# A change to a kernel

A Trainium2 kernel in raw Bass. Each change is traced through the code before it is run; then its result is given, and at the end why.

## The inputs

From the reference program:

~~~python
D_MODEL = 1024
BATCH = 1
SEQ = 1024
DEPTH = 2
DEC_BATCH = 8
DEC_SEQ = 1
PAST_LEN = 256
PAGE_SIZE = 128
N_EVEN = (DEPTH + 1) // 2
N_ODD = DEPTH // 2
MIX_WIDTH = D_MODEL
A_WIDTH = MIX_WIDTH // 2
A_GROUPS = 4
A_GROUP_DIM = A_WIDTH // A_GROUPS
A_CHUNK = 128
B_HEADS = 4
B_HEAD_DIM = (MIX_WIDTH // 2) // B_HEADS
B_WIDTH = B_HEADS * B_HEAD_DIM
B_CONV = 4
B_CHUNK = 64
C_HEADS = 8
C_HEAD_DIM = MIX_WIDTH // (2 * C_HEADS)
C_VDIM = 2 * C_HEAD_DIM
C_QBLOCK = 128
D_FF = ((8 * D_MODEL // 3 + 127) // 128) * 128
FFN_CONV = 3
EPS = 1e-6
EVEN_IN = 2 * A_WIDTH + 4 * B_WIDTH + 2 * B_HEADS
EVEN_SPLITS = [A_WIDTH, 2 * A_WIDTH, 2 * A_WIDTH + 3 * B_WIDTH, 2 * A_WIDTH + 4 * B_WIDTH, 2 * A_WIDTH + 4 * B_WIDTH + B_HEADS]
ODD_IN = 3 * MIX_WIDTH
kernel_name = "hybrid_gmlp_gdn_diffattn_step"
~~~

The reference program's inputs, by name, type and shape:

~~~text
x_prompt: float32 [1, 1024, 1024]
x_sample: float32 [8, 1, 1024]
cache_k: float32 [1, 20, 128, 8, 2, 64]
cache_v: float32 [1, 20, 128, 8, 128]
page_table: int32 [8, 2]
state_gdn: float32 [1, 8, 4, 128, 128]
state_gdn_conv: float32 [1, 8, 3, 1536]
state_ffn_conv: float32 [2, 8, 2, 2816]
norm_mix_pre: float32 [2, 1024]
norm_mix_post: float32 [2, 1024]
norm_ffn_pre: float32 [2, 1024]
norm_ffn_post: float32 [2, 1024]
w_in_even: float32 [1, 1024, 3080]
a_v_norm: float32 [1, 512]
a_w_s: float32 [1, 4, 128, 128]
a_b_s: float32 [1, 4, 128]
b_conv_w: float32 [1, 4, 1536]
b_a_log: float32 [1, 4]
b_dt_bias: float32 [1, 4]
b_out_norm: float32 [1, 128]
w_out_even: float32 [1, 1024, 1024]
w_in_odd: float32 [1, 1024, 3072]
c_lambda: float32 [1, 4, 64]
c_subln: float32 [1, 128]
w_out_odd: float32 [1, 1024, 1024]
w_ffn_gate: float32 [2, 1024, 2816]
w_ffn_up: float32 [2, 1024, 2816]
w_ffn_conv: float32 [2, 3, 2816]
b_ffn_conv: float32 [2, 2816]
w_ffn_down: float32 [2, 2816, 1024]
~~~

## The kernel

This version passes the check below. Parts that the changes do not touch are left out, as marked.

~~~python
import math
from contextlib import ExitStack
import numpy as np
import concourse.bass as bass
from concourse import mybir
ALU = mybir.AluOpType
ACT = mybir.ActivationFunctionType
F32 = mybir.dt.float32
F32R = mybir.dt.float32r
I32 = mybir.dt.int32
AX_X = mybir.AxisListType.X
P = 128
D = 1024
KD = D // P
PROMPT = 1024
SAMPLES = 8
TOK = PROMPT + SAMPLES
CH = TOK // 3
NCHUNK = PROMPT // P
# ... lines 20 to 22 left out
HEADS_B = 4
# ... lines 24 to 29 left out
C_ID, C_INCL, C_STRICT, C_ONE = 0, 128, 256, 384
# ... lines 31 to 72 left out
        first = C_HEAD + HEAD_COLS * h
        c[:, first], c[:, first + 1], c[:, first + 2] = slopes[h], -slopes[h], 64.0 ** -0.5 / slopes[h]
    return c
class Steps:
    def __init__(self, eng, sem, base=0):
        self.eng, self.sem, self.base, self.n = eng, sem, base, 0
# ... lines 79 to 100 left out
def ones_times(pe, T, r, src, first=True, last=True):
    for c in range(3):
        ins = pe.matmul(T.ps[:, 3 * r + c, 0:CH], T.con[:, C_ONE:C_ONE + P], src[:, c * CH:(c + 1) * CH],
                        start=first, stop=last)
    return ins
def rsqrt_of(act, steps, out, sums, scale, eps_col):
    steps.done(act.activation(out, sums, ACT.Ln, scale=scale, bias=eps_col))
    return act.activation(out, out, ACT.Exp, scale=-0.5)
ROOT_TABLES = "natural_log_exp_and_others"
class TileSquares:
    def __init__(self, sem, T, bufs):
        self.T, self.bufs = T, bufs
        self.squared, self.summed = [sem("squared0"), sem("squared1")], [sem("summed0"), sem("summed1")]
    def scalar(self, act, m, n, r):
        act.wait_ge(self.summed[r], n)
        act.activation(self.bufs[r], one(self.T.acc, m), ACT.Square).then_inc(self.squared[r], 1)
# ... lines 117 to 120 left out
class WeightFeed:
    SLOTS = 4
    def __init__(self, nc, T, name, matrices, column, buf, half):
        sem = lambda n: nc.alloc_semaphore(name + n)
# ... lines 125 to 130 left out
        self.column, self.buf, self.half = column, buf, half
# ... lines 132 to 139 left out
    def hi_half(self, act, j, i):
        act.wait_ge(self.landed[self.buf(j)], 16 * i + 16)
        act.wait_ge(self.made[j], i)
        act.activation(self.slot_h[j], self.source(j), ACT.Copy).then_inc(self.hi[j], 1)
    def lo_half(self, pool, j, i):
        pool.wait_ge(self.hi[j], i + 1)
        pool.tensor_tensor(self.slot_l[j], self.source(j), self.slot_h[j], ALU.subtract).then_inc(self.lo[j], 1)
# ... lines 147 to 181 left out
def stage_project(nc, T, name, source, feed, m_tiles, out_scratch=None, tail=None, conv=None, summed=True):
# ... lines 183 to 185 left out
    PAD = 3
    with ExitStack() as ctx:
        sb = lambda n, s, d=F32: ctx.enter_context(nc.sbuf_tensor(name + n, s, d))
        sem = lambda n: nc.alloc_semaphore(name + n)
# ... lines 190 to 203 left out
        if conv is not None:
# ... lines 205 to 210 left out
            conved, silued, kept = sem("conved"), sem("silued"), sem("kept")
# ... lines 212 to 219 left out
        with nc.Block() as block:
            @block.sync
            def _(sp):
                def store(j, i, convolved, acted):
                    if out_scratch is not None:
                        if convolved:
                            sp.wait_ge(silued, BODY * (i - c0) + j + 1)
                            src = cv[:, j % 2, :]
                        elif acted is not None:
                            sp.wait_ge(activated[j], acted)
                            src = out[:, j % 2, PAD:]
                        else:
                            sp.wait_ge(moved[j], i + 1)
                            src = out[:, j % 2, PAD:]
# ... lines 234 to 264 left out
            def _(pool):
# ... lines 266 to 291 left out
                if tail is not None:
                    pool.wait_ge(hi[0], n_iter + 1)
                    pool.tensor_tensor(slot_l[0], traw, slot_h[0], ALU.subtract).then_inc(lo[0], 1)
            @block.scalar
            def _(act):
# ... lines 297 to 303 left out
                def iteration(i, convolved, after):
                    for j in range(BODY):
# ... lines 306 to 308 left out
                        if convolved:
                            act.wait_ge(conved, BODY * (i - 1 - c0) + j + 1)
                            act.activation(cv[:, j % 2, :], cv[:, j % 2, :], ACT.Silu).then_inc(silued, 1)
# ... lines 312 to 321 left out
                for j in range(BODY):
                    if conv is not None:
                        activate(j, n_iter - 1, conv.AFTER)
                    if tail is not None and j == 0:
                        act.wait_ge(t_in, 32)
                        act.wait_ge(made[0], n_iter)
                        act.activation(slot_h[0], traw, ACT.Copy).then_inc(hi[0], 1)
# ... lines 329 to 413 left out
def stage_out_ffn(nc, T, name, layer, out_feed, x_scratch, rows_of_gain, feed, w_down, w_conv, b_conv, state, out_prompt,
# ... lines 415 to 418 left out
    with ExitStack() as ctx:
        sb = lambda n, s, d=F32: ctx.enter_context(nc.sbuf_tensor(name + n, s, d))
        sem = lambda n: nc.alloc_semaphore(name + n)
# ... lines 422 to 443 left out
        cut = lambda t, k, c: t[:, k, CH * c:CH * c + CH]
# ... lines 445 to 447 left out
        sq = [third(gate[:, 2:2 + TOK], n) for n in range(2)]
# ... lines 449 to 464 left out
        was_scaled, n_hi, n_lo, x_out, act_own = sem("was_scaled"), sem("n_hi"), sem("n_lo"), sem("x_out"), sem("act_own")
# ... lines 466 to 490 left out
        with nc.Block() as block:
            @block.sync
            def _(sp):
# ... lines 494 to 528 left out
                for cols, dst in rows:
                    for first, src in ((0, state[layer].rearrange("b j c -> (b j) c")), (2 * SAMPLES, w_conv),
                                       (2 * SAMPLES + 3, b_conv)):
                        sp.dma_start(dst[first:first + src.shape[0], :], src[:, cols]).then_inc(rows_in, 16)
# ... lines 533 to 555 left out
                for cols, src in rows:
                    sp.dma_start(out_prompt[layer, 0][:, cols], src[0:2, :]).then_inc(out_done, 16)
                    sp.dma_start(out_sample[layer, :, 1, cols], src[2:KEEP, :]).then_inc(out_done, 16)
# ... lines 559 to 594 left out
            def _(act):
                steps = Steps(act, act_own)
                def input_hi(k, c):
                    act.activation(cut(T.hh, k, c), cut(T.acc, k, c), ACT.Copy).then_inc(o_hi, 1)
                def weight_hi(m):
                    act.wait_ge(w_in[m % 4], 16 * (m // 4) + 16)
                    act.activation(w_h[m], w_raw[m % 4], ACT.Copy).then_inc(w_hi, 1)
                def square(c, m):
                    n = KD * c + m
                    if c:
                        act.wait_ge(unit_made, n + 1)
                        act.activation(cut(T.acc, m, c), unit(c, m), ACT.Copy).then_inc(moved, 1)
# ... lines 607 to 615 left out
                    act.activation(dst, cut(T.acc, m, c), ACT.Square).then_inc(squared, 1)
# ... lines 617 to 621 left out
                def square_x(c, k):
# ... lines 623 to 638 left out
                    act.activation(dst, cut(T.acc, k, c), ACT.Square).then_inc(x_squared, 1)
# ... lines 640 to 644 left out
                def next_hi(c, k):
                    act.wait_ge(was_scaled, KD * c + k + 1)
                    act.activation(cut(T.hh, k, c), scaled[k % 2], ACT.Copy).then_inc(n_hi, 1)
                def split(s, g):
                    feed.hi_half(act, s, g)
# ... lines 650 to 652 left out
                def first_gate(c):
# ... lines 654 to 658 left out
                    act.activation(gate[:, 2 + CH * c:2 + CH * c + CH], T.ps[:, c, 0:CH], ACT.Copy).then_inc(
                        first_in if c < 2 else gate_in, 1)
                def tile(t, g):
# ... lines 662 to 664 left out
                    act.activation(chunks(gate[:, 2:2 + TOK]), region(T.ps, 0), ACT.Copy).then_inc(gate_in, 1)
# ... lines 666 to 670 left out
                def split_down(g):
                    act.wait_ge(in_d, 16 * g + 16)
                    act.wait_ge(made_d, KD * g)
                    act.activation(down_h, raw_d, ACT.Copy).then_inc(hi_d, 1)
# ... lines 675 to 697 left out
                def end_square(n):
# ... lines 699 to 708 left out
                    act.activation(dst, cut(T.acc, m, c), ACT.Square).then_inc(squared, 1)
# ... lines 710 to 714 left out
                def end_square_x(c, k):
# ... lines 716 to 727 left out
                    act.activation(dst, cut(T.acc, k, c), ACT.Square).then_inc(x_squared, 1)
# ... lines 729 to 733 left out
                def end_hi(c, k):
                    act.wait_ge(was_scaled, NX + KD * c + k + 1)
                    act.activation(cut(T.hh, k, c), scaled[k % 2], ACT.Copy).then_inc(n_hi, 1)
                def query_hi(m):
# ... lines 738 to 742 left out
                    act.activation(q_h[m], queries.raw[m % 4], ACT.Copy).then_inc(q_hi, 1)
                def move_query(q):
# ... lines 745 to 748 left out
                    act.activation(cut(T.acc, m, c), end_bank(NX + q), ACT.Copy).then_inc(q_moved, 1)
# ... lines 750 to 798 left out
                act.wait_ge(n_lo, NX)
# ... lines 800 to 811 left out
                for b in keep_order:
                    act.activation(end_kept(b), flat[:, 512 * b:min(512 * b + 512, FF)], ACT.Copy).then_inc(keep_moved, 1)
# ... lines 814 to 854 left out
                if closing is not None:
# ... lines 856 to 861 left out
                    for t in (0, 1, 2, 3, 4, 5, 7):
# ... lines 863 to 865 left out
                        act.activation(y[t % 4], y_set(t), ACT.Copy).then_inc(y_moved, 1)
            @block.gpsimd
            def _(pool):
                def split(s, g):
                    feed.lo_half(pool, s, g)
# ... lines 871 to 874 left out
                def group(g, more):
# ... lines 876 to 880 left out
                    pool.tensor_tensor(down_l, raw_d, down_h, ALU.subtract).then_inc(lo_d, 1)
# ... lines 882 to 885 left out
                    elif queries is not None:
                        for m in range(2):
                            pool.wait_ge(q_hi, m + 1)
                            pool.tensor_tensor(q_l[m], queries.raw[m], q_h[m], ALU.subtract).then_inc(q_lo, 1)
# ... lines 890 to 893 left out
            def _(pe):
                def ones(dst, src, first=True, last=True):
# ... lines 896 to 911 left out
                def post_sum(c):
# ... lines 913 to 915 left out
                    ones(post, sum1[c % 2]).then_inc(post_made, 1)
                def second_sum(c):
# ... lines 918 to 920 left out
                    ones(second, sum2).then_inc(second_made, 1)
                def last_sum(k):
# ... lines 923 to 925 left out
                    ones(second, last_sq[k % 4], k == 0, k == KD - 1).then_inc(second_made, 1)
                def first_unit(s, c):
                    pe.wait_ge(lo[s], 1)
                    for k in range(KD):
                        pe.wait_ge(n_lo, KD * c + k + 1)
# ... lines 931 to 970 left out
                def end_sum(c):
# ... lines 972 to 974 left out
                    ones(end_post[c], sum1[c]).then_inc(post_made, 1)
                def end_last(m):
# ... lines 977 to 979 left out
                    ones(end_post[2], end_sq[(2 * KD + m) % 4], m == 0, m == KD - 1).then_inc(post_made, 1)
                def end_first_x(k):
                    pe.wait_ge(x_squared, NX + k + 1)
                    ones(second, x_first[k % 2], k == 0, k == KD - 1).then_inc(second_made, 1)
                def end_sum_x(c):
                    pe.wait_ge(rooted2, 3 + c)
                    pe.wait_ge(x_added, X_ADDS + 7 * c)
                    ones(second, x_sum[c]).then_inc(second_made, 1)
                def query(q):
# ... lines 989 to 997 left out
                    for k in range(KD):
                        if m == 0:
                            pe.wait_ge(n_lo, NX + KD * c + k + 1)
# ... lines 1001 to 1101 left out
            def _(dve):
                def input_lo(k, c):
                    dve.wait_ge(o_hi, (k + 1) if c == 0 else KD + 2 * k + c)
                    dve.tensor_tensor(cut(T.hl, k, c), cut(T.acc, k, c), cut(T.hh, k, c), ALU.subtract).then_inc(o_lo, 1)
                def move(c, m):
# ... lines 1107 to 1110 left out
                    dve.tensor_copy(cut(T.acc, m, c), unit(c, m)).then_inc(moved, 1)
                def add(c, m):
# ... lines 1113 to 1115 left out
                    dve.tensor_tensor(sum1[c % 2], sum1[c % 2], sq[m % 2], ALU.add).then_inc(added, 1)
# ... lines 1117 to 1131 left out
                def scale(c, k):
# ... lines 1133 to 1135 left out
                    if n >= 2:
                        dve.wait_ge(n_lo, n - 1)
# ... lines 1138 to 1140 left out
                def next_lo(c, k):
                    dve.wait_ge(n_hi, KD * c + k + 1)
                    dve.tensor_tensor(cut(T.hl, k, c), scaled[k % 2], cut(T.hh, k, c), ALU.subtract).then_inc(n_lo, 1)
# ... lines 1144 to 1162 left out
                def split(steps, t, g):
                    dve.wait_ge(multiplied, 2 * g + t + 1)
                    steps.done(dve.tensor_copy(ah[:, t, :], conv[:]))
                    dve.tensor_tensor(al[:, t, :], conv[:], ah[:, t, :], ALU.subtract).then_inc(a_ready, 1)
                    dve.wait_ge(a_ready, 2 * g + t + 1)
# ... lines 1168 to 1190 left out
                def weight_lo(m):
                    dve.wait_ge(w_hi, m + 1)
                    dve.tensor_tensor(w_l[m], w_raw[m % 4], w_h[m], ALU.subtract).then_inc(w_lo, 1)
# ... lines 1194 to 1221 left out
                def end_scale(c, k):
# ... lines 1223 to 1226 left out
                    if n >= 2:
                        dve.wait_ge(n_lo, NX + n - 1)
                    dve.scalar_tensor_tensor(out=scaled[k % 2], in0=cut(T.acc, k, c), scalar=T.gain[:, k, 1:2], in1=sum2,
                                             op0=ALU.mult, op1=ALU.mult).then_inc(was_scaled, 1)
                def end_lo(c, k):
                    dve.wait_ge(n_hi, NX + KD * c + k + 1)
                    dve.tensor_tensor(cut(T.hl, k, c), scaled[k % 2], cut(T.hh, k, c), ALU.subtract).then_inc(n_lo, 1)
# ... lines 1234 to 1239 left out
                def query_lo(m):
                    dve.wait_ge(q_hi, m + 1)
                    dve.tensor_tensor(q_l[m], queries.raw[m % 4], q_h[m], ALU.subtract).then_inc(q_lo2, 1)
# ... lines 1243 to 1296 left out
                dve.wait_ge(n_lo, NX)
# ... lines 1298 to 1341 left out
                    dve.wait_ge(y_turned, 9)
                    dve.tensor_copy(ys, T.ps[0:SAMPLES, 6:8, :].rearrange("p b n -> p (b n)")).then_inc(y_moved2, 1)
def open_trunk(nc, ctx):
# ... lines 1345 to 1356 stand in the diff
    def __init__(self, nc, T, name, columns):
        self.ctx, self.nc, self.T, self.name, self.columns = ExitStack(), nc, T, name, columns
    def __enter__(self):
        self.T.wh = self.ctx.enter_context(self.nc.sbuf_tensor(self.name + "wh", [P, self.columns], F32R))
# ... lines 1361 to 1371 stand in the diff
    return made
HOLDERS = []
class split_pair:
    def __init__(self, nc, T, name):
        self.ctx, self.nc, self.T, self.name = ExitStack(), nc, T, name
    def __enter__(self):
        self.T.pair_base = self.nc.sbuf_base
        self.T.hh = self.ctx.enter_context(self.nc.sbuf_tensor(self.name + "hi", [P, KD, TOK], F32R))
        self.T.hl = self.ctx.enter_context(self.nc.sbuf_tensor(self.name + "lo", [P, KD, TOK], F32R))
    def __exit__(self, *exc):
        return self.ctx.__exit__(*exc)
def over(ap, n):
    return ap.unsqueeze(1).to_broadcast([ap.shape[0], n, ap.shape[-1]])
def per_column(ap, w):
    return ap.unsqueeze(2).to_broadcast([ap.shape[0], ap.shape[1], w])
class TileFeed:
    SLOTS = 2
    def __init__(self, nc, T, name, w, tiles, column):
        sem = lambda n: nc.alloc_semaphore(name + n)
# ... lines 1391 to 1393 left out
    def slots(self, nc, ctx, name):
        self.slot_h, self.slot_l = ([ctx.enter_context(nc.sbuf_tensor(f"{name}{n}{b}", [P, KD, P], F32R))[:]
# ... lines 1396 to 1400 left out
    def hi_half(self, act, n, loads):
        act.wait_ge(self.landed[n % 2], 16 * loads)
        act.activation(self.slot_h[n % 2], self.raw[n % 2], ACT.Copy).then_inc(self.hi, 1)
    def lo_half(self, pool, n):
        pool.wait_ge(self.hi, n + 1)
        pool.tensor_tensor(self.slot_l[n % 2], self.raw[n % 2], self.slot_h[n % 2], ALU.subtract).then_inc(self.lo, 1)
E_V, E_U, E_CONV, E_GATES, E_Z, E_TILES = 0, 4, 8, 20, 21, 25
def even_column(n):
    first = ((E_V, 4), (E_U, 0), (E_CONV, 8), (E_GATES, 24), (E_Z, 20))
    start, tile = [f for f in first if f[0] <= n][-1]
    return P * (tile + n - start)
class TokenRows:
    def __init__(self, nc, ctx, T, qkv, pre, gain_rows, x_prompt, x_sample, gains):
        sem = lambda n: nc.alloc_semaphore("tr_" + n)
        self.T, self.x_prompt, self.x_sample, self.gains = T, x_prompt[0], x_sample.rearrange("b s d -> (b s) d"), gains
        lent = qkv[:].rearrange("p m n -> p (m n)")
# ... lines 1417 to 1421 left out
        self.halves = [T.acc[:, 0:4, :], qkv[:, 0:4, :]]
        self.sums = ctx.enter_context(nc.sbuf_tensor("tr_sums", [P, 2, NCHUNK + 1], F32))
        self.ident_in, self.rest_in, self.broadcast, self.small_in = (
            sem(n) for n in "ident_in rest_in broadcast small_in".split())
# ... lines 1426 to 1441 left out
    def sync_small(self, sp):
        sp.dma_start(self.raw[NCHUNK], self.x_sample).then_inc(self.small_in, 16)
        for n, g in enumerate(self.gains):
            sp.dma_start(self.gain_in[2 * n:2 * n + 2, :], g).then_inc(self.small_in, 16)
    def scalar_root(self, act, t):
        n, steps = self.rows(t), Steps(act, self.own, 2 * t)
        total, root = self.sums[0:n, 0, t:t + 1], self.sums[0:n, 1, t:t + 1]
        self.landed(act, t)
        steps.done(act.activation(self.T.sqsum[0:n, 0:D], self.raw[t], ACT.Square, accum_out=total))
        steps.done(act.activation(root, total, ACT.Ln, scale=1.0 / D, bias=self.T.eps[0:n, :]))
        act.activation(root, root, ACT.Exp, scale=-0.5).then_inc(self.rooted, 1)
    def vector_norm(self, dve, t):
# ... lines 1454 to 1459 left out
        dve.scalar_tensor_tensor(out=self.normed[t], in0=self.raw[t], scalar=self.sums[0:n, 1, t:t + 1],
                                 in1=self.gain_rows[0:n, :], op0=ALU.mult, op1=ALU.mult).then_inc(self.norm_done, 1)
    def tensor_raw(self, pe, t):
        self.landed(pe, t)
        for half in range(2):
            if t > 0:
                pe.wait_ge(self.raw_moved[half], t)
            if t == NCHUNK:
                for k in range(KD):
                    src = (self.raw[t], self.gain_in)[half]
                    ins = pe.transpose(self.T.ps[:, 6 + half, 8 * k:8 * k + 8], src[:, P * k:P * k + P], self.T.ident[0:8, 0:8])
            else:
                for k in range(4):
                    ins = pe.transpose(self.T.ps[:, 6 + half, P * k:P * k + P],
                                       self.raw[t][:, P * (4 * half + k):P * (4 * half + k) + P], self.T.ident)
            ins.then_inc(self.raw_turned, 1)
    def tensor_normed(self, pe, t):
        pe.wait_ge(self.norm_done, t + 1)
        n = self.rows(t)
        for half in range(2 if t < NCHUNK else 1):
            if t > 0:
                pe.wait_ge(self.lo, 2 * t - 1 + half)
            for k in range(4 if t < NCHUNK else KD):
                ins = pe.transpose(self.T.ps[:, 4 + half, n * k:n * k + n],
                                   self.normed[t][:, P * (4 * half + k):P * (4 * half + k) + P], self.T.ident[0:n, 0:n])
            ins.then_inc(self.turned, 1)
    def split_view(self, t, half):
        if t == NCHUNK:
            return self.T.ps[:, 4, 0:8 * KD].rearrange("p (k n) -> p k n", n=SAMPLES), slice(0, KD)
        return self.T.ps[:, 4 + half, :].rearrange("p (k n) -> p k n", n=P), slice(4 * half, 4 * half + 4)
    def scalar_split(self, act, t):
        for half in range(2 if t < NCHUNK else 1):
            src, k = self.split_view(t, half)
            act.wait_ge(self.turned, 2 * t + half + 1)
            act.activation(self.T.hh[:, k, self.columns(t)], src, ACT.Copy).then_inc(self.hi, 1)
    def vector_split(self, dve, t):
        for half in range(2 if t < NCHUNK else 1):
            src, k = self.split_view(t, half)
            dve.wait_ge(self.hi, 2 * t + half + 1)
            dve.tensor_tensor(self.T.hl[:, k, self.columns(t)], src, self.T.hh[:, k, self.columns(t)], ALU.subtract
                              ).then_inc(self.lo, 1)
    def vector_raw(self, dve, t):
# ... lines 1502 to 1504 left out
        else:
            for part in range(2):
                src = self.T.ps[:, 6, 32 * part:32 * part + 32].rearrange("p (k n) -> p k n", n=SAMPLES)
                ins = dve.tensor_copy(self.halves[part][:, :, self.columns(t)], src)
        ins.then_inc(self.raw_moved[0], 1)
    def scalar_raw(self, act, t):
        act.wait_ge(self.raw_turned, 2 * t + 2)
        if t < NCHUNK:
            out, src = self.halves[1][:, :, self.columns(t)], self.T.ps[:, 7, :].rearrange("p (k n) -> p k n", n=P)
        else:
            out, src = self.T.gain[:], self.T.ps[:, 7, 0:64].rearrange("p (k n) -> p k n", n=8)
        act.activation(out, src, ACT.Copy).then_inc(self.raw_moved[1], 1)
    def store(self, sp, x_scratch):
        xs = x_scratch.rearrange("(k p) n -> k p n", p=P)
        for half in range(2):
            sp.wait_ge(self.raw_moved[half], NCHUNK + 1)
# ... lines 1521 to 1524 left out
def stage_even(nc, T, tokens, x_scratch, feed, qkv, gates, w_conv, conv_state, conv_prompt, conv_sample, v_gain, w_s, b_s, chunk_v,
               a_log, dt_bias, consts, ready):
    G, M, TAPS, PAD = 4, 3 * HEADS_B, 4, 3
    ROWS, KEEP = 3 * SAMPLES + 4, 3 + SAMPLES
    last_step = E_TILES
    with ExitStack() as ctx:
# ... lines 1531 to 1536 stand in the diff
        rest = 2048 + 3 * TOK
        prm = T.wraw[:, rest:rest + M * ROWS].rearrange("p (t r) -> p t r", r=ROWS)
        last = T.wraw[:, rest + M * ROWS:rest + M * (ROWS + KEEP)].rearrange("p (t r) -> p t r", r=KEEP)
# ... lines 1540 to 1542 left out
        used = [G * TOK]
        lent = qkv[:].rearrange("p m n -> p (m n)")
        def borrow(width):
            first = used[0]
# ... lines 1547 to 1553 stand in the diff
        w00, gain, sm = borrow(G), borrow(G), four(borrow(G * SAMPLES))
        cv, incl = T.sqsum[0:SAMPLES, 0:G * P], T.con[:, C_INCL:C_INCL + P]
        u, v = T.acc[:, 0:G, :], T.acc[:, G:2 * G, :]
        hr = slice(32, 32 + HEADS_B)
# ... lines 1558 to 1563 stand in the diff
        v_squared, v_summed, v_logged, v_rooted, v_normed = (
            sem(n) for n in "v_squared v_summed v_logged v_rooted v_normed".split())
        turned, vt_moved, mixed_made, mix_moved, mix_own = (
            sem(n) for n in "turned vt_moved mixed_made mix_moved mix_own".split())
        cv_turned, cv_moved, cv_out = sem("cv_turned"), sem("cv_moved"), sem("cv_out")
        n_squared, n_summed, n_logged, n_rooted, n_scaled = (
            sem(n) for n in "n_squared n_summed n_logged n_rooted n_scaled".split())
# ... lines 1571 to 1577 left out
        cut = lambda ap, c: ap[:, c * CH:(c + 1) * CH]
        loads = lambda n: n // 2 + 1 + (n % 2 == 0 and n >= E_GATES)
        sums = T.ps[:, 4:7, 0:CH]
# ... lines 1581 to 1586 left out
        with nc.Block() as block:
            @block.sync
            def _(sp):
# ... lines 1590 to 1600 left out
                sp.dma_start(T.con[:, P:512], consts[:, P:512]).then_inc(x.rest_in, 16)
# ... lines 1602 to 1640 left out
            def _(pe):
# ... lines 1642 to 1644 left out
                def times(n, c, k, first, final):
                    for m, (w, h) in enumerate(((feed.slot_h, T.hh), (feed.slot_h, T.hl), (feed.slot_l, T.hh))):
                        ins = pe.matmul(bank(n, c), w[n % 2][:, k, :], cut(h[:, k, :], c),
                                        start=first and m == 0, stop=final and m == 2)
# ... lines 1649 to 1688 left out
                def tile(n):
                    pe.wait_ge(feed.lo, n + 1)
                    for c in range(3):
                        free(n, c)
# ... lines 1693 to 1701 stand in the diff
                        pe.wait_ge(vt_moved, c - 1)
                    for g in range(G):
                        ins = pe.transpose(T.ps[:, 6 + c % 2, P * g:P * g + P], v[:, g, P * c:P * c + P], T.ident)
# ... lines 1705 to 1714 left out
                for n in range(1, E_TILES):
                    if n > 1:
                        tile(n)
                    if n == 1:
                        for half in range(2):
                            pe.wait_ge(x.raw_moved[half], NCHUNK + 1)
                        pe.wait_ge(rows_in, 32)
                        for t in range(M):
                            ins = pe.transpose(T.ps[:, 7, ROWS * t:ROWS * t + ROWS], small_rows[:, P * t:P * t + P],
# ... lines 1724 to 1733 stand in the diff
                        for g in range(G):
                            ins = pe.transpose(T.ps[:, 7, P * g:P * g + P], wn[:, g, :], T.ident)
                        ins.then_inc(w_turned, 1)
# ... lines 1737 to 1746 left out
                            mix(c)
                    for c in (2 * (n - 8), 2 * (n - 8) + 1):
                        if 0 <= c < NCHUNK:
# ... lines 1750 to 1761 stand in the diff
                        for t in range(M):
                            ins = pe.transpose(kept_flat[:, P * t:P * t + P], last[:, t, :], T.ident)
                        ins.then_inc(k_turned, 1)
            @block.scalar
            def _(act):
                def take_unit(n, c):
# ... lines 1768 to 1770 left out
                    act.activation(cut(T.acc[:, row, :], c), bank(n, c), function).then_inc(act_took, 1)
# ... lines 1772 to 1796 left out
                for s in range(1, last_step + 1):
# ... lines 1798 to 1813 left out
                    if convolved(s - 2):
                        m = s - 2 - E_CONV
                        act.wait_ge(conved, m + 1)
                        act.activation(qkv[:, m, :], qkv[:, m, :], ACT.Silu).then_inc(silued, 1)
# ... lines 1818 to 1826 stand in the diff
                        act.wait_ge(v_logged, 1)
                        act.activation(v_rstd, v_rstd, ACT.Exp, scale=-0.5).then_inc(v_rooted, 1)
                    for c in (2 * (s - 9), 2 * (s - 9) + 1):
                        if 0 <= c < NCHUNK:
                            act.wait_ge(turned, c + 1)
# ... lines 1832 to 1837 stand in the diff
                        if m >= 2:
                            act.wait_ge(n_scaled, m - 1)
# ... lines 1840 to 1851 stand in the diff
                        act.activation(gates[0:HEADS_B, :], gates[0:HEADS_B, :], ACT.Sigmoid)
                        act.wait_ge(g1, 1)
                        steps.done(act.activation(t1[hr, :], t1[hr, :], ACT.Exp, scale=-1.0))
                        steps.note(act.activation(t1[hr, :], t1[hr, :], ACT.Ln, bias=T.one[hr, :]))
# ... lines 1856 to 1858 left out
            def _(dve):
                def move(n):
                    t = n - E_CONV
                    for c in range(3):
# ... lines 1863 to 1865 left out
                        if n == E_GATES:
                            dve.tensor_copy(cut(gates[:], c), T.ps[0:64, (3 * n + c) % 4, 0:CH]).then_inc(dve_took, 1)
                        else:
                            dve.tensor_copy(pre[:, n % 2, PAD + c * CH:PAD + (c + 1) * CH], bank(n, c)).then_inc(dve_took, 1)
                def convolve(steps, n):
# ... lines 1871 to 1873 left out
                    src, cv_p, cv_s = pre[:, n % 2, :], qkv[:, m, 0:PROMPT], qkv[:, m, PROMPT:TOK]
                    dve.wait_ge(dve_took, 3 * m + 3)
                    steps.note(dve.tensor_scalar(cv_p, src[:, 0:PROMPT], tap[0], None, ALU.mult))
                    steps.done(dve.tensor_scalar(cv_s, st[0], tap[0], None, ALU.mult))
                    for j in range(1, TAPS - 1):
                        steps.note(dve.scalar_tensor_tensor(out=cv_p, in0=src[:, j:j + PROMPT], scalar=tap[j], in1=cv_p,
# ... lines 1880 to 1882 left out
                    dve.scalar_tensor_tensor(out=qkv[:, m, :], in0=src[:, PAD:], scalar=tap[TAPS - 1], in1=qkv[:, m, :],
# ... lines 1884 to 1906 left out
                split(2)
                for t in range(3, NCHUNK):
                    norm(t + 1)
# ... lines 1910 to 1915 stand in the diff
                        dve.wait_ge(rows_turned, 1)
                        dve.tensor_copy(prm, T.ps[:, 7, 0:M * ROWS].rearrange("p (t r) -> p t r", r=ROWS)).then_inc(prm_done, 1)
                        dve.memset(pre[:, :, 0:PAD], 0.0)
                    if s == 4:
                        dve.wait_ge(x.rest_in, 16)
                        dve.wait_ge(w_turned, 1)
                        dve.tensor_tensor(wt, four(T.ps[:, 7, :]), over(incl, G), ALU.mult).then_inc(w_masked, 1)
                    if s == 7:
                        dve.wait_ge(v_rooted, 1)
                        for g in range(G):
                            dve.scalar_tensor_tensor(out=v[:, g, :], in0=v[:, g, :], scalar=gain[:, g:g + 1], in1=v_rstd,
# ... lines 1927 to 1946 left out
                    if 15 <= s <= 22:
# ... lines 1948 to 1950 left out
                        dve.scalar_tensor_tensor(out=qkv[:, m, :], in0=qkv[:, m, :], scalar=factor, in1=rstd[m % 2],
# ... lines 1952 to 1971 left out
            def _(pool):
                for n in range(2):
                    feed.lo_half(pool, n)
                for s in range(1, last_step + 1):
# ... lines 1976 to 1979 left out
                            pool.wait_ge(feed.lo, s + 2)
                            pool.memset(feed.raw[0], 0.0).then_inc(t_zero, 1)
                    if convolved(s - 1):
# ... lines 1983 to 1988 stand in the diff
        self.block = T.sqsum[:, 512:512 + (LEVELS + 1) * BLOCK + 8]
        self.masks = self.block[:, 0:LEVELS * BLOCK].rearrange("p (l n) -> p l n", l=LEVELS)
        self.ident = self.block[:, LEVELS * BLOCK:(LEVELS + 1) * BLOCK]
        self.own = self.block[:, (LEVELS + 1) * BLOCK:]
        self.sel = T.wraw[0:64, 5632:6144].rearrange("p (h n) -> p h n", h=HEADS_B)
    def load(self, sp):
        sp.dma_start(self.block, self.consts[:, C_BLOCK:C_END]).then_inc(self.landed, 16)
        for half in range(2):
            sp.dma_start(self.sel[32 * half:32 * half + 32],
                         self.consts[32 * half:32 * half + 32, C_SEL + 512 * half:C_SEL + 512 * half + 512]
                         .rearrange("p (h n) -> p h n", h=HEADS_B)).then_inc(self.landed, 16)
def stage_delta(nc, T, qkv, gates, ready, state_out, state_in, sample_out, g_out, first_weights):
# ... lines 2001 to 2004 left out
    with ExitStack() as ctx:
        sb = lambda n, s, d=F32: ctx.enter_context(nc.sbuf_tensor("gd_" + n, s, d))
        sem = lambda n: nc.alloc_semaphore("gd_" + n)
# ... lines 2008 to 2039 left out
        Q = lambda c, h: qkv[:, h, cols(c)]
        K = lambda c, h: qkv[:, H + h, cols(c)]
        V = lambda c, h: qkv[:, 2 * H + h, cols(c)]
# ... lines 2043 to 2055 left out
        with nc.Block() as block:
            @block.tensor
            def _(pe):
                def spread_gates(c):
# ... lines 2060 to 2067 left out
                    for h in heads:
                        for half in range(2):
                            r = slice(32 * half, 32 * half + 32)
                            pe.matmul(bank[1 - half][:, h, :], sel[r, h, :], gates[r, cols(c)],
# ... lines 2072 to 2309 left out
            def _(dve):
# ... lines 2311 to 2332 left out
                def first(c):
                    dve.wait_ge(masked, c + 1)
                    dve.tensor_tensor(ttc[:, c % 3], over(ident[:], H), am[:, c % 2, 0], ALU.subtract).then_inc(first_tt, 1)
# ... lines 2336 to 2338 left out
                def update(c, l):
# ... lines 2340 to 2344 left out
                    dve.tensor_tensor(tc[:, c % 3], tc[:, c % 3], small[5], ALU.subtract).then_inc(updated, 1)
# ... lines 2346 to 2479 left out
            def _(act):
# ... lines 2481 to 2497 left out
                def take_keys(c):
# ... lines 2499 to 2501 left out
                    act.activation(kbe[:, c % 3], bank[3], ACT.Copy).then_inc(k_taken, 1)
                def take_values(c):
                    act.wait_ge(v_turned, c + 1)
                    act.activation(qkv[:, 2 * H:3 * H, cols(c)], bank[2], ACT.Copy).then_inc(v_taken, 1)
                def move_p1(c, l):
                    act.wait_ge(p1_made, (SMALL - 1) * c + l)
                    act.activation(p1[:], small[4], ACT.Copy).then_inc(p1_moved, 1)
# ... lines 2509 to 2513 left out
                def move_p6(c):
                    act.wait_ge(p6_made, c + 1)
                    act.activation(p6[rows(2, 2)], wide[rows(2, 2)], ACT.Copy).then_inc(p6_moved, 1)
                def move_w2(c):
                    act.wait_ge(w2_made, c + 1)
                    act.activation(w2[:, c % 2], bank[7], ACT.Copy, scale=-1.0).then_inc(w2_moved, 1)
# ... lines 2520 to 2536 left out
                def sample_rows(b):
                    act.wait_ge(kq_s_made, 2 * b + 2)
                    act.activation(kq_rows[:, 4 * b:4 * b + 4, :], bank[6 + b], ACT.Copy).then_inc(kq_s_moved, 1)
                def sample_take():
                    act.wait_ge(s_turned, 1)
                    act.activation(ktut[:], T.ps[:, 0, 0:2 * P], ACT.Copy).then_inc(s_taken, 1)
# ... lines 2543 to 2635 left out
def mixer_even(nc, T, x_t, tokens, ins, outs, consts, first_weights):
    with ExitStack() as ctx:
        qkv = ctx.enter_context(nc.sbuf_tensor("qkv", [P, 3 * HEADS_B, TOK], F32))
# ... lines 2639 to 2699 left out
def stage_heads(nc, T, weights, samples, consts, nlam, subln_cols, subln_rows, c_lambda, c_subln, page_table, k_out, v_out,
# ... lines 2701 to 2720 left out
    with ExitStack() as ctx:
        sb = lambda n, s, d=F32: ctx.enter_context(nc.sbuf_tensor("at_" + n, s, d))
        sem = lambda n: nc.alloc_semaphore("at_" + n)
# ... lines 2724 to 2790 left out
        with nc.Block() as block:
# ... lines 2792 to 2853 left out
            def _(pe):
# ... lines 2855 to 2873 left out
                def turn_kv(g, n):
# ... lines 2875 to 2879 left out
                    src = kv[n // 2]
# ... lines 2881 to 2993 left out
                def sample_output():
# ... lines 2995 to 2999 left out
                    pe.matmul(T.ps[:, 1, 0:J], T.con[:, C_ONE:C_ONE + P], ssq, start=True, stop=True).then_inc(ss_made, 1)
# ... lines 3001 to 3019 left out
            def _(act):
                def hi_weights(b, g):
                    act.wait_ge(w_landed[b], 16 * g + 16)
                    act.wait_ge(unit_made, UNITS * (g - 1) + 3 * b + 3)
                    act.activation(slot_h[b][:], raw[b], ACT.Copy).then_inc(w_hi[b], 1)
                def move_v(g, c):
# ... lines 3026 to 3028 left out
                    act.activation(vin[:, c * CH:(c + 1) * CH], unit_bank, ACT.Copy).then_inc(v_moved, 1)
                def take_columns(h, p):
                    act.activation(cur[:, p, :], table[:, bass.ds(h * HEAD_COLS, HEAD_COLS)], ACT.Copy).then_inc(cur_done, 1)
                def split_hi(h, p, n):
                    cols = slice(HALF * n, HALF * n + HALF)
                    act.activation(kh[:, cols], kin[:, cols], ACT.Copy).then_inc(hi_done, 1)
# ... lines 3035 to 3040 left out
                def take_kv(g, n):
                    act.wait_ge(kv_turned, 4 * g + n + 1)
                    dst = (kt, vt)[n // 2]
                    act.activation(dst[:, 4 * (n % 2):4 * (n % 2) + 4, :], T.ps[:, 7, :].rearrange("p (t e) -> p t e", t=4),
                                   ACT.Copy).then_inc(kv_taken, 1)
# ... lines 3046 to 3051 left out
                def square(h, p, i):
                    act.wait_ge(o_moved, NQ * h + i + 1)
                    act.wait_ge(squared, NQ * h + i)
                    act.activation(junk[:], o[:, p, i, :], ACT.Square, accum_out=ms[:, p, i:i + 1]).then_inc(squared, 1)
# ... lines 3056 to 3079 left out
                def take_output(h, n):
                    act.wait_ge(o_turned, 2 * h + n + 1)
                    act.sem_inc(act_free, 1)
                    act.activation(T.acc[:, bass.ds(h, 1), 512 * n:512 * n + 512].rearrange("p a n -> p (a n)"),
                                   T.ps[:, 7, :], ACT.Copy).then_inc(o_taken, 1)
                def head(h, p, more, more2, first):
                    for i in range(NQ):
# ... lines 3087 to 3112 left out
                        if i in (5, 6) and not more:
                            act.wait_ge(rows_turned, i - 4)
                            act.activation(row_out[i - 5], row_banks, ACT.Copy).then_inc(rows_moved, 1)
# ... lines 3116 to 3125 left out
                def start():
                    act.preload_act_table_set(ROOT_TABLES)
                    for b in range(2):
                        act.wait_ge(w_landed[b], 16)
                        act.activation(slot_h[b][:], raw[b], ACT.Copy).then_inc(w_hi[b], 1)
# ... lines 3131 to 3138 left out
                    for c in range(3):
                        act.wait_ge(unit_made, 3 + c + 1)
                        act.activation(vin[:, c * CH:(c + 1) * CH], unit_bank, ACT.Copy).then_inc(v_moved, 1)
# ... lines 3142 to 3148 left out
            def _(dve):
# ... lines 3150 to 3156 left out
                def split_lo(h, p, n):
# ... lines 3158 to 3160 left out
                    dve.tensor_tensor(kl[:, cols], kin[:, cols], kh[:, cols], ALU.subtract).then_inc(lo_done, 1)
# ... lines 3162 to 3290 left out
                def start():
                    own = Steps(dve, lam_own)
                    dve.wait_ge(w_hi[0], 1)
                    dve.tensor_tensor(slot_l[0][:], raw[0], slot_h[0][:], ALU.subtract).then_inc(w_lo[0], 1)
# ... lines 3295 to 3300 left out
                    dve.scalar_tensor_tensor(out=nlam, in0=lsum[:, 1:2], scalar=-LAM_INIT, in1=lsum[:, 0:1], op0=ALU.add,
                                             op1=ALU.subtract).then_inc(lam_done, 1)
# ... lines 3303 to 3360 left out
        T = open_trunk(nc, ctx)
# ... lines 3362 to 3395 left out
    arrays, ins, outs = {}, {}, {}
# ... lines 3397 to 3399 left out
        ins[name] = nc.dram_tensor(f"in_{name}", a.shape, mybir.dt.from_np(a.dtype), kind="ExternalInput").ap()
    arrays["in_constants"] = shape_constants()
    consts = nc.dram_tensor("in_constants", [P, C_END], F32, kind="ExternalInput").ap()
    for name, shape in _OUTS:
# ... lines 3404 to 3407 left out
~~~

## The check

Each version is built for the chip and then run in the instruction-level simulator with its race detector on. The run must end, and the outputs must be finite and agree with the reference within bounds. A version can fail by a data race, a semaphore race, a deadlock, NaN or inf, wrong values, a read of memory that it has not written, or a refusal by the build. The simulator fills memory that was never written with NaN and refuses most reads of bytes that still belong to an earlier tile.

## Change 1, to the kernel above

~~~diff
--- before.py
+++ after.py
@@ -1345,12 +1345,14 @@
     T = Trunk()
     sb = lambda n, s, d=F32: ctx.enter_context(nc.sbuf_tensor(n, s, d))
     T.ps = ctx.enter_context(nc.psum_tensor("ps", [P, 8, 512], F32))
+    T.wraw_base = nc.sbuf_base
     T.wraw = sb("wraw", [P, 6144])
     T.con, T.eps = sb("con_sb", [P, 512]), sb("eps", [P, 1])
     T.ident = T.con[:, C_ID:C_ID + P]
     T.one = sb("one", [P, 1])
     T.gain = sb("gain", [P, KD, 8])
     T.acc = sb("acc", [P, KD, TOK])
+    T.sqsum_base = nc.sbuf_base
     T.sqsum = sb("sqsum", [P, TOK])
     return T
 class split_weights:
@@ -1361,11 +1363,11 @@
         self.T.wl = self.ctx.enter_context(self.nc.sbuf_tensor(self.name + "wl", [P, self.columns], F32R))
     def __exit__(self, *exc):
         return self.ctx.__exit__(*exc)
-def placed_again(nc, base, shapes):
+def placed_again(nc, base, shapes, dtype=F32):
     kept, nc.sbuf_base = nc.sbuf_base, base
     made = []
     for name, shape in shapes:
-        holder = nc.sbuf_tensor(name, shape, F32)
+        holder = nc.sbuf_tensor(name, shape, dtype)
         HOLDERS.append(holder)
         made.append(holder.__enter__()[:])
     nc.sbuf_base = kept
@@ -1531,6 +1533,8 @@
         sb = lambda n, s, d=F32: ctx.enter_context(nc.sbuf_tensor("ev_" + n, s, d))
         sem = lambda n: nc.alloc_semaphore("ev_" + n)
         pre, rstd1, col = sb("pre", [P, 2, PAD + TOK]), sb("rstd", [P, TOK]), sb("col", [P, 3])
+        ones, = placed_again(nc, T.sqsum_base + 4 * 768, [("ev_ones", [P, P])], F32R)
+        sq_lo, sq_hi = placed_again(nc, T.wraw_base + 4 * 2048, [("ev_sq_lo", [P, TOK]), ("ev_sq_hi", [P, TOK])], F32R)
         x = TokenRows(nc, ctx, T, qkv, pre, rstd1, *tokens)
         wide = lambda n: T.wraw[:, 2048 + TOK * n:2048 + TOK * n + TOK]
         sq, rstd = [wide(0), wide(1)], [wide(2), rstd1[:]]
@@ -1547,7 +1551,7 @@
             used[0] += width
             assert used[0] <= M * TOK
             return lent[:, first:first + width]
-        v_sq, v_rstd = [borrow(TOK), borrow(TOK)], borrow(TOK)
+        v_rstd = borrow(TOK)
         four = lambda ap: ap.rearrange("p (g n) -> p g n", g=G)
         vt, mixed = ([four(borrow(G * P)) for _ in range(2)] for _ in range(2))
         wn, wt, bias = (four(borrow(G * P)) for _ in range(3))
@@ -1558,6 +1562,7 @@
         dx, t1, t2, reset = sq[0], sq[1], rstd[0], rstd[1]
         unit_made, act_took, dve_took = sem("unit_made"), sem("act_took"), sem("dve_took")
         rows_in, rows_turned, prm_done, conv_own = sem("rows_in"), sem("rows_turned"), sem("prm_done"), sem("conv_own")
+        ones_done, v_hi, v_lo, n_hi, n_lo = (sem(n) for n in "ones_done v_hi v_lo n_hi n_lo".split())
         conved, silued, kept, k_turned, k_moved, k_out = (
             sem(n) for n in "conved silued kept k_turned k_moved k_out".split())
         par_in, w_turned, w_masked = sem("par_in"), sem("w_turned"), sem("w_masked")
@@ -1693,9 +1698,11 @@
                         for k in range(KD):
                             ins = times(n, c, k, k == 0, k == KD - 1)
                         ins.then_inc(unit_made, 1)
-                def add_sums(src, first, final):
-                    for c in range(3):
-                        ins = pe.matmul(sums[:, c, :], T.con[:, C_ONE:C_ONE + P], cut(src, c), start=first, stop=final)
+                def add_sums(first, final):
+                    for half, src in enumerate((sq_hi, sq_lo)):
+                        for c in range(3):
+                            ins = pe.matmul(sums[:, c, :], ones, cut(src, c), start=first and half == 0,
+                                            stop=final and half == 1)
                     return ins
                 def turn(c):
                     if c >= 2:
@@ -1724,10 +1731,10 @@
                                                T.ident[0:ROWS, 0:ROWS])
                         ins.then_inc(rows_turned, 1)
                     if 2 <= n <= 5:
-                        pe.wait_ge(v_squared, n - 1)
+                        pe.wait_ge(v_lo, n - 1)
                         if n == 2:
-                            pe.wait_ge(x.rest_in, 16)
-                        add_sums(v_sq[n % 2], n == 2, n == 5).then_inc(v_summed, 1)
+                            pe.wait_ge(ones_done, 1)
+                        add_sums(n == 2, n == 5).then_inc(v_summed, 1)
                     if n == 3:
                         pe.wait_ge(par_in, 64)
                         pe.wait_ge(prm_done, 1)
@@ -1750,12 +1757,12 @@
                             turn(c)
                     if 13 <= n <= 20:
                         m = n - 13
-                        pe.wait_ge(n_squared, m + 1)
+                        pe.wait_ge(n_lo, m + 1)
                         if m == 0:
                             pe.wait_ge(mix_moved, NCHUNK)
                         else:
                             pe.wait_ge(n_logged, m)
-                        add_sums(sq[m % 2], True, True).then_inc(n_summed, 1)
+                        add_sums(True, True).then_inc(n_summed, 1)
                     if n == 22:
                         pe.wait_ge(kept, M)
                         pe.wait_ge(n_logged, 2 * HEADS_B)
@@ -1818,9 +1825,11 @@
                     if 2 <= s <= 5:
                         g = s - 2
                         act.wait_ge(act_took, over_by(g + 1))
-                        if g >= 2:
-                            act.wait_ge(v_summed, g - 1)
-                        act.activation(v_sq[g % 2], v[:, g, :], ACT.Square).then_inc(v_squared, 1)
+                        if g >= 1:
+                            act.wait_ge(v_summed, g)
+                        act.activation(sq[0], v[:, g, :], ACT.Square).then_inc(v_squared, 1)
+                        act.wait_ge(v_squared, g + 1)
+                        act.activation(sq_hi, sq[0], ACT.Copy).then_inc(v_hi, 1)
                     if s == 6:
                         act.wait_ge(v_summed, G)
                         act.activation(chunks(v_rstd), sums, ACT.Ln, scale=1.0 / (G * P), bias=T.eps[:]).then_inc(v_logged, 1)
@@ -1832,6 +1841,14 @@
                             if c >= 2:
                                 act.wait_ge(mixed_made, c - 1)
                             act.activation(vt[c % 2], four(T.ps[:, 6 + c % 2, :]), ACT.Copy).then_inc(vt_moved, 1)
+                    if 13 <= s <= 20:
+                        m = s - 13
+                        act.wait_ge(silued, m + 1)
+                        if m >= 1:
+                            act.wait_ge(n_summed, m)
+                        act.activation(sq[0], qkv[:, m, :], ACT.Square).then_inc(n_squared, 1)
+                        act.wait_ge(n_squared, m + 1)
+                        act.activation(sq_hi, sq[0], ACT.Copy).then_inc(n_hi, 1)
                     if 14 <= s <= 21:
                         m = s - 14
                         act.wait_ge(n_summed, m + 1)
@@ -1840,12 +1857,6 @@
                         act.activation(chunks(rstd[m % 2]), sums, ACT.Ln, bias=T.eps[:]).then_inc(n_logged, 1)
                         act.wait_ge(n_logged, m + 1)
                         act.activation(rstd[m % 2], rstd[m % 2], ACT.Exp, scale=-0.5).then_inc(n_rooted, 1)
-                    if 13 <= s <= 20:
-                        m = s - 13
-                        act.wait_ge(silued, m + 1)
-                        if m >= 2:
-                            act.wait_ge(n_summed, m - 1)
-                        act.activation(sq[m % 2], qkv[:, m, :], ACT.Square).then_inc(n_squared, 1)
                     if s == 23:
                         steps = Steps(act, g_act)
                         act.wait_ge(dve_took, 3 * (E_GATES - E_CONV) + 3)
@@ -1910,6 +1921,8 @@
                     raw(t + 1)
                     split(t)
                 split(NCHUNK)
+                dve.wait_ge(x.rest_in, 16)
+                dve.tensor_copy(ones, T.con[:, C_ONE:C_ONE + P]).then_inc(ones_done, 1)
                 conv_steps = Steps(dve, conv_own)
                 for s in range(1, last_step + 1):
                     if s == 2:
@@ -1983,6 +1996,12 @@
                         m = s - 1 - E_CONV
                         pool.wait_ge(dve_took, 3 * m + 3)
                         pool.tensor_copy(last[:, m, :], pre[:, (s - 1) % 2, PROMPT:PAD + TOK]).then_inc(kept, 1)
+                    if 2 <= s <= 5:
+                        pool.wait_ge(v_hi, s - 1)
+                        pool.tensor_tensor(sq_lo, sq[0], sq_hi, ALU.subtract).then_inc(v_lo, 1)
+                    if 13 <= s <= 20:
+                        pool.wait_ge(n_hi, s - 12)
+                        pool.tensor_tensor(sq_lo, sq[0], sq_hi, ALU.subtract).then_inc(n_lo, 1)
 class DeltaConstants:
     def __init__(self, nc, T, consts):
         self.landed, self.loads, self.consts = nc.alloc_semaphore("gd_const_in"), 3, consts
~~~

### Trace

1. The diff, hunk by hunk.
- `open_trunk`: records `T.wraw_base` and `T.sqsum_base` before those tensors.
- `placed_again`: gains a `dtype`, default F32.
- `stage_even` setup: F32R `ones` at `T.sqsum` columns 768 to 895; `sq_lo` and `sq_hi` in `T.wraw` from column 2048.
- `v_sq` leaves the borrowed columns of `qkv`.
- Semaphores `ones_done`, `v_hi`, `v_lo`, `n_hi`, `n_lo` are added.
- PE: `add_sums` makes two passes, hi then lo, into PSUM banks 4 to 6; waits become `v_lo`, `ones_done`, `n_lo`.
- ACT: Square into `sq[0]`, Copy into `sq_hi`; the `13 <= s <= 20` block moves ahead of the `14 <= s <= 21` block.
- DVE: copies `ones` after `split(NCHUNK)`.
- Pool: subtracts into `sq_lo` at steps 2..5 and 13..20.

2. Addresses. `wide(0)` is wraw columns 2048..3079 and `wide(1)` 3080..4111. `placed_again` places in list order and each tensor is 4128 bytes (129 times 32), so `sq_lo` lies on `sq[0]` and `sq_hi` on `sq[1]`. Does the first overlap lose data? The subtract `pool.tensor_tensor(sq_lo, sq[0], sq_hi, ALU.subtract)` is then exactly in place, element on element, and nothing needs the raw square afterwards. The acc tensor is 33024 bytes, a multiple of 32, so no gap is expected before `sqsum`.

3. Operands. The existing `lo_half` already has Pool subtract into an F32R slot, and ACT Copy already writes F32R. `ones`, `sq_hi` and `sq_lo` are all F32R, so both matmul operands match. Each output is 344 fp32, inside one bank of 512. Pool touches only SBUF here, which suits its lack of a PSUM port.

4. First pass, v groups. At s=2, g=0, ACT squares into `sq[0]` (`v_squared` 1), waits `v_squared` 1, copies to `sq_hi` (`v_hi` 1). Pool at s=2 waits `v_hi` 1, subtracts, `v_lo` 1. PE at n=2 waits `v_lo` 1 and `ones_done` 1. At g=1 one buffer must be reused: `act.wait_ge(v_summed, g)` waits 1, posted on PE's last matmul. As the Trainium skill says, matmuls complete in program order, so all six reads are over. At g=3, s=5, the wait is `v_summed` 3 and PE at n=5 waits `v_lo` 4. Counts agree.

5. Second pass. At s=13, m=0, no `n_summed` wait stands before the Square, but ACT passed `act.wait_ge(v_summed, G)` at s=6, so the fourth v sum is finished. Middle trip m=4, s=17: ACT waits `n_summed` 4, posts `n_squared` 5 and `n_hi` 5; Pool waits s-12 = 5; PE at n=17 waits `n_lo` 5. Last trip m=7, s=20: all values are 8.

6. Does the moved block deadlock? At s=14 ACT squares m=1 after `n_summed` 1, which PE posts at n=13. ACT then does Ln for m=0 (`n_logged` 1). PE at n=14 waits `n_lo` 2 and `n_logged` 1, both from ACT's step 14 and Pool's step 14. Nothing in ACT's step 14 needs PE's sum of n=14. Pool at s=14 waits `dve_took` for tile 13, which PE computes at n=13, before it waits `n_hi`. The printed waits form no cycle.

7. Accumulation. `start=first and half == 0` sets the flag on the first hi matmul of each bank only; the lo matmul adds where that one set the bits. For v, n=3..5 add without start; the final stop falls on half 1. Each c has its own bank, so no start clears another group. The sum is hi plus lo, close to the fp32 square.

8. `ones`. DVE waits `x.rest_in` 16, covering the single DMA of `consts[:, P:512]`, so columns 384..511 are present. ACT's token squares write `sqsum[0:n, 0:D]`, covering columns 768..895. `vector_norm` consumes `sums[..., 1, t]` for t=8 before the last split, a value made by the root that follows every square; its wait is in left-out lines, but `split(NCHUNK)` waits `hi` through PE's `turned` and `norm_done`. `cv` uses columns 0..511 only.

9. `DeltaConstants.block` starts at sqsum column 512 and has (LEVELS+1)*BLOCK+8 columns. Could its load land on `ones`? The values of LEVELS and BLOCK are left out, as is the place of `load`. BLOCK 32 with LEVELS 5 would end at 712, BLOCK 64 with LEVELS 6 at 968. The start at 768 looks chosen past the block's end, yet no printed line confirms it. This remains open.

10. Removal of `v_sq` shifts the loans by 2064 columns. `v_rstd` is now 4128..5159 (qkv row 4), `vt` 5160..6183 (row 5), `mixed` 6184..7207 (mostly row 6), `wn`, `wt`, `bias` 7208..8743 (rows 6 to 8). `convolve` writes row m after tile 8+m. Row 4 follows tile 12; `v_rstd` is read by the v scaling at s=7, earlier on DVE. Row 5 follows tile 13; the last `vt` is moved at s=12, and PE at n=13 waits `mix_moved` for all 8 chunks. The margin shrinks by two rows. DVE's mix lines are left out, so the exact edge is unseen; by step numbers mixing precedes row 5.

11. Earlier use of wide(0) and wide(1). The squares `sq` were written there from s=13 and are now written from s=2. Could `small_rows`, 1536 columns read by PE at n=1, lie there? Its definition is left out. No printed tensor occupies those columns at steps 2 to 5; `feed.raw` fits the first 2048 columns and `prm` starts at 5144.

12. Later use: `dx` and `t1` alias `sq[0]` and `sq[1]` for the gates. ACT at s=21 waits `n_summed` 8 and DVE scales m=7 at s=22 on its root, so the s=23 gate work that is printed follows PE's last read.

13. Weighing. The handshake of square, hi, lo and sum closes at every count, precision holds, and no wait is lost: every dropped `n_summed` or `v_summed` wait is replaced by a stronger one. The riskiest new access is ACT reusing the single `sq[0]`, closed by `act.wait_ge(v_summed, g)` and `act.wait_ge(n_summed, m)`. The open places are aliases in left-out lines (steps 9 to 11); were one real, it would show as a data race. The forecast is a pass.

Verdict before the run: it passes the check (chance of passing: 66 in 100).

### Result

The version passed the check.

## Why change 1 passed

A near version read memory that it had not written, or went out of bounds:

~~~text
RuntimeError: Attempt to read data for sbuf tensor con_sb (id: 7) accessed memory that's potentially conflicting with
  - ev_ones (line 1372, 
~~~

From that version to this one:

~~~diff
--- before.py
+++ after.py
@@ -1348,5 +1348,4 @@
     T.wraw_base = nc.sbuf_base
     T.wraw = sb("wraw", [P, 6144])
-    T.con_base = nc.sbuf_base
     T.con, T.eps = sb("con_sb", [P, 512]), sb("eps", [P, 1])
     T.ident = T.con[:, C_ID:C_ID + P]
@@ -1354,4 +1353,5 @@
     T.gain = sb("gain", [P, KD, 8])
     T.acc = sb("acc", [P, KD, TOK])
+    T.sqsum_base = nc.sbuf_base
     T.sqsum = sb("sqsum", [P, TOK])
     return T
@@ -1534,5 +1534,5 @@
         sem = lambda n: nc.alloc_semaphore("ev_" + n)
         pre, rstd1, col = sb("pre", [P, 2, PAD + TOK]), sb("rstd", [P, TOK]), sb("col", [P, 3])
-        ones, = placed_again(nc, T.con_base + 4 * C_ONE, [("ev_ones", [P, P])], F32R)
+        ones, = placed_again(nc, T.sqsum_base + 4 * 768, [("ev_ones", [P, P])], F32R)
         sq_lo, sq_hi = placed_again(nc, T.wraw_base + 4 * 2048, [("ev_sq_lo", [P, TOK]), ("ev_sq_hi", [P, TOK])], F32R)
         x = TokenRows(nc, ctx, T, qkv, pre, rstd1, *tokens)
~~~

The easiest place to break was the second names laid on live bytes. `ones` now stands on `T.sqsum` from column 768, away from `T.con`. `dve.tensor_copy(ones, T.con[:, C_ONE:C_ONE + P])` writes it there, and `pe.wait_ge(ones_done, 1)` holds PE until then. The constants keep their `con_sb` name.

The near version placed it at `T.con_base + 4 * C_ONE`, exactly the source columns. Its message, a read of `con_sb` "potentially conflicting with" `ev_ones`, fits this rule: bytes last written under one tensor's name are refused to most reads under another's. The refused read is likely a later one of `T.con[:, C_ONE:C_ONE + P]`, as `sample_output` still makes; the message does not name the instruction.

`sq_lo` and `sq_hi` share bytes with `sq[0]` and `sq[1]` but obey the rule. ACT rewrites `sq[0]` by Square before ACT and Pool read it, Pool then rewrites it as `sq_lo`, and PE reads it under that name. `act.wait_ge(v_summed, g)` and `act.wait_ge(n_summed, m)` keep the next Square behind PE's reads. That the near version's values would be harmless on a chip is not run.

The trace in hindsight. The forecast was right. Steps 2, 4 and 5 decided it: the in-place subtract and the single-buffer handshake. Step 8 placed `ones` and found its writer, but no step tested ownership by tensor name, the fault the near version met; step 2 asked only whether data is lost. Step 5's "all values are 8" is false: at s=20 ACT waits `n_summed` 7 and PE waits `n_logged` 7; `silued`, `n_squared`, `n_hi` and `n_lo` are 8. Step 13's claim that a real alias "would show as a data race" is also too narrow: the near version's alias ended in a refused read. Steps 8 to 12 rested partly on left-out lines (`vector_norm` waits, LEVELS and BLOCK, mix lines, `small_rows`). The pass shows no conflict there that the simulator caught; it does not give the hidden sizes.

To carry over. When a change lays a second tensor name on existing bytes, check that every later read under the old name follows a new write under that name; copying equal values in place does not satisfy this simulator.
